# A change to a kernel

A Trainium2 kernel in raw Bass for eight cores. Each change is traced through the code before it is run; then its result is given, and at the end why.

## The inputs

From the reference program:

~~~python
D_MODEL = 2048
BATCH = 4
SEQ = 2048
DEPTH = 1
DEC_BATCH = 128
DEC_SEQ = 1
RWKV_HEADS = 16
HEAD_SIZE = 64
RWKV_WIDTH = RWKV_HEADS * HEAD_SIZE
LORA_RANK = 64
LRU_WIDTH = 1024
LRU_BLOCKS = 16
LRU_BLOCK = LRU_WIDTH // LRU_BLOCKS
CONV_W = 4
LRU_C = 8.0
SHIFT_W = 3 * RWKV_WIDTH + 2 * LORA_RANK
IN_W = SHIFT_W + RWKV_WIDTH + 2 * LRU_WIDTH + 2 * D_MODEL
RMS_EPS = 1e-6
GN_EPS = 1e-5 * HEAD_SIZE
def setup_inputs(seed: int = 0) -> dict:
    key = jax.random.key(seed)
    ks = jax.random.split(key, 32)
    f32 = jnp.float32
    L = DEPTH
    def nrm(k, shape, scale):
        return jax.random.normal(k, shape, f32) * scale
    a_c = jax.random.uniform(ks[26], (L, LRU_WIDTH), f32, minval=0.9, maxval=0.999)
    a_base = a_c ** (1.0 / LRU_C)
    lru_lambda = jnp.log(a_base) - jnp.log1p(-a_base)
    return {
        "x_prompt": nrm(ks[0], (BATCH, SEQ, D_MODEL), 1.0),
        "x_sample": nrm(ks[1], (DEC_BATCH, DEC_SEQ, D_MODEL), 1.0),
        "state_shift": nrm(ks[2], (L, DEC_BATCH, SHIFT_W), 1.0),
        "state_wkv": nrm(ks[3], (L, DEC_BATCH, RWKV_HEADS, HEAD_SIZE, HEAD_SIZE), 0.3),
        "state_conv": nrm(ks[4], (L, DEC_BATCH, CONV_W - 1, LRU_WIDTH), 1.0),
        "state_lru": nrm(ks[5], (L, DEC_BATCH, LRU_WIDTH), 0.5),
        "norm_g": 1.0 + nrm(ks[6], (L, D_MODEL), 0.02),
        "w_in": nrm(ks[7], (L, D_MODEL, IN_W), D_MODEL ** -0.5),
        "rwkv_mu": jax.random.uniform(ks[8], (L, SHIFT_W), f32),
        "w_decay0": jax.random.uniform(ks[9], (L, RWKV_WIDTH), f32, minval=-5.0, maxval=-0.5),
        "w_decay_up": nrm(ks[10], (L, LORA_RANK, RWKV_WIDTH), 0.5 * LORA_RANK ** -0.5),
        "w_iclr0": nrm(ks[11], (L, RWKV_WIDTH), 0.3),
        "w_iclr_up": nrm(ks[12], (L, LORA_RANK, RWKV_WIDTH), LORA_RANK ** -0.5),
        "k_k": 0.85 + nrm(ks[13], (L, RWKV_WIDTH), 0.05),
        "k_a": 1.0 + nrm(ks[14], (L, RWKV_WIDTH), 0.05),
        "r_k": nrm(ks[15], (L, RWKV_HEADS, HEAD_SIZE), 0.1),
        "ln_x_g": 1.0 + nrm(ks[16], (L, RWKV_WIDTH), 0.02),
        "ln_x_b": nrm(ks[17], (L, RWKV_WIDTH), 0.02),
        "w_out_rwkv": nrm(ks[18], (L, RWKV_WIDTH, D_MODEL), RWKV_WIDTH ** -0.5),
        "conv_w": nrm(ks[19], (L, CONV_W, LRU_WIDTH), CONV_W ** -0.5),
        "conv_b": nrm(ks[20], (L, LRU_WIDTH), 0.02),
        "lru_gx_w": nrm(ks[21], (L, LRU_BLOCKS, LRU_BLOCK, LRU_BLOCK), LRU_BLOCK ** -0.5),
        "lru_gx_b": nrm(ks[22], (L, LRU_WIDTH), 0.02),
        "lru_ga_w": nrm(ks[23], (L, LRU_BLOCKS, LRU_BLOCK, LRU_BLOCK), LRU_BLOCK ** -0.5),
        "lru_ga_b": nrm(ks[24], (L, LRU_WIDTH), 0.02),
        "lru_lambda": lru_lambda,
        "w_out_lru": nrm(ks[25], (L, LRU_WIDTH, D_MODEL), LRU_WIDTH ** -0.5),
        "w_out": nrm(ks[27], (L, D_MODEL, D_MODEL), D_MODEL ** -0.5),
        "final_norm_g": 1.0 + nrm(ks[28], (D_MODEL,), 0.02),
    }
~~~

## The kernel

This version passes the check below. Parts that the changes do not touch are left out, as marked.

~~~python
import numpy as np
import concourse.bass as bass
import concourse.mybir as mybir
from concourse.bass_utils import run_bass_kernel_spmd
F32 = mybir.dt.float32
BF16 = mybir.dt.bfloat16
AF = mybir.ActivationFunctionType
ALU = mybir.AluOpType
AX = mybir.AxisListType
NCORES = 8
D = 2048
CW = 1024
INW = 10368
SHW = 3200
PT = 512
NS = 16
NCOL = PT + NS
NCH = 8
G0, MU0, WD0, WI0, KK0, KA0, RK0, LG0, LB0, CW0, CB0, GXB0, GAB0, LAM0, NPV = (
    0, 16, 41, 49, 57, 65, 73, 81, 89, 97, 129, 137, 145, 153, 161)
DSC = 0.6065306597126334
ROWS = [slice(0, 64), slice(64, 128)]
FULL = [False, False, True, True]
SAMP = [False, False, False, True]
RINGS = {"z": [0, 1], "m": [3, 4], "p": [2, 5, 6], "c": [7], "mz": [0, 1, 2], "my": [4, 5, 6], "ms": [3, 7]}
NW = 6
NWO = 11
TILES = [8, 0, 1, 2, 3, 4, 5, 6, 7]
def unit(n):
    return n // 16 * 2 + n % 2, n % 16 // 2
class Plan:
    def __init__(self):
        self.steps = []
        self.bank = {}
        self.fills = [0] * 8
        self.turn = dict.fromkeys(RINGS, 0)
        self.blocks = []
        self.block = {}
        self.last = []
        self.num = {}
        self.count = {}
        self.held = {}
    def fix(self, key, b):
        self.bank.setdefault(key, []).append((b, self.fills[b]))
        self.fills[b] += 1
    def take(self, key, name, n=1, until=None):
        for _ in range(n):
            ring = RINGS[name]
# ... lines 49 to 58 left out
    def use(self, name, where, key):
        if name not in self.block:
            self.block[name] = len(self.blocks)
            self.blocks.append((name, where))
            self.last.append(key)
        self.last[self.block[name]] = key
    def add(self, *st):
# ... lines 66 to 69 left out
        if k in ("z", "rg", "lz", "lg"):
            key = st[:-1]
            if st[-1] == 0:
                self.take(key, "z", until=({"z": "sh", "rg": "rs", "lz": "lc", "lg": "lo"}[k],) + key[1:])
                col = {"z": lambda: st[3] * 8 + st[2], "rg": lambda: 25 + st[2], "lz": lambda: 33 + st[2],
                       "lg": lambda: 41 + st[2]}[k]()
                self.use((k, p // 2) + key[2:], col, key)
            elif st[-1] == 3 and (SAMP[p] or k == "z" and st[3] == 0 and p == 2):
                self.take(key, "m")
        elif k == "z24":
            self.take(st, "z")
            if SAMP[p]:
                self.take(st, "m")
            self.use((k, p // 2), 24, st)
        elif k in ("xt", "xts", "st", "tk", "am", "y1", "lx", "ly", "wv", "ta", "pp", "rt", "y"):
            self.take(st, "p")
        elif k == "lora":
            self.take(st, "m", 4 if SAMP[p] else 2)
        elif k in ("kks", "bos", "pm", "pv"):
            self.take(st, "m", 2 if SAMP[p] else 1)
        elif k == "g":
            self.take(st, "c")
        elif k == "sb":
            self.take(st, "p", 2)
        elif k == "lgate":
            for _ in range(2):
                self.take(st, "p")
                if SAMP[p]:
                    self.take(st, "m")
        elif k in ("mz", "my"):
            self.take(st, k, 2)
            self.take(st, "ms")
            if k == "mz":
                self.use(st, 49 + st[2] * 16 + st[1], st)
        elif k == "ot":
            self.take(st, "ms")
        elif k == "fo":
            for cg in range(4):
                self.fix(st, self.num[st] % 2 * 4 + cg)
        self.steps.append(st)
WEIGHT = {"z": 2, "rg": 2, "lz": 2, "lg": 2, "h": 1.5, "g": 1.5, "y": 2, "kks": 2, "bos": 2, "pm": 3, "pv": 3, "lora": 1,
          "sb": 3}
def merged(*streams):
    rows = []
    for j, x in enumerate(streams):
        w = [0 if st[0] in ("sh", "rs", "lc", "lo") else WEIGHT.get(st[0], 1) for st in x]
        at = mid = 0
        for st, v in zip(x, w):
            mid = (at + v / 2) / sum(w) if v else mid
            rows.append((mid, j, st))
            at += v
    return [st for _, _, st in sorted(rows, key=lambda row: row[:2])]
def quarters(*key):
    return [key + (q,) for q in range(4)]
def part1(n, lb=None):
    out = []
    p, hp = unit(n) if n < 32 else (3, 7)
    if n < 32:
        for g in range(3) if FULL[p] else (1, 2):
            out += quarters("z", p, hp, g) + [("sh", p, hp, g)]
    if lb is not None:
        l = unit(lb)
        out += quarters("lz", *l) + [("lc",) + l]
    if n < 32:
        out += [("lora", p, hp)]
    if lb is not None:
        out += [("lgate",) + l]
    if n < 32:
        out += [("kk", p, hp), ("kks", p, hp), ("cl", p, hp), ("kkr", p, hp), ("av", p, hp), ("km", p, hp)]
        if FULL[p]:
            out += [("bo", p, hp), ("bos", p, hp)]
    if lb is not None:
        out += [("la",) + l]
    if n < 32:
        out += [("ex", p, hp), ("b2", p, hp)]
    if lb is not None:
        out += [("lh",) + l]
        if FULL[l[0]]:
            out += quarters("lg", *l) + [("lo",) + l]
    return out
def part2(n):
    p, hp = unit(n)
    gs = range(2) if FULL[p] else range(1)
    out = [("am", p, hp, 1, g) for g in gs] + [("y1", p, hp)] + [("am", p, hp, 0, g) for g in gs] + [("qa", p, hp)]
    out += [("lx", p, hp, 0, 0), ("ly", p, hp, 0), ("tk", p, hp, 0), ("tk", p, hp, 1)]
    for lev in range(1, 4):
        out += [("lx", p, hp, lev, 0), ("lx", p, hp, lev, 1), ("ly", p, hp, lev)]
        if lev == 1:
            out.append(("wv", p, hp))
    out += [("ly", p, hp, 4), ("lx", p, hp, 4, 0), ("lx", p, hp, 5, 0), ("ta", p, hp, 0), ("ta", p, hp, 1), ("pp", p, hp)]
    return out + ([("rt", p, hp)] if FULL[p] else [])
def chain(n):
    p, hp = unit(n)
    return [("h0", p, hp), ("g", p, hp)] + [("h", p, hp, ch) for ch in range(NCH)]
def post(n):
    p, hp = unit(n)
    out = []
    if SAMP[p]:
        out += [("sb", p, hp, i) for i in range(5)] + [("sy", p, hp)]
    out += [("pm", p, hp)] + quarters("rg", p, hp)
    return out + [("rs", p, hp), ("pv", p, hp), ("pn", p, hp), ("po", p, hp)]
def xstage(p):
    return [("x", p, t) for t in range(4)] + [("xt", p, k) for k in range(16)]
def planned():
    plan = Plan()
    out = xstage(0) + [("z24", 0)] + merged(part1(0), xstage(1)) + [("z24", 1)] + [("st", i) for i in range(5)]
    out += merged(part2(0), part1(1))
    xs = xstage(2) + xstage(3) + [("x", 3, 4), ("xts", 3)]
    for n in range(32):
        p, hp = unit(n)
        share = xs[(n - 1) * len(xs) // 12:n * len(xs) // 12] if 1 <= n <= 12 else []
        if n == 14:
            out.append(("z24", 2))
        if n == 15:
            out.append(("z24", 3))
        out += merged(*[x for x in (chain(n), part2(n + 1) if n < 31 else [], part1(n + 2, n), post(n - 1) if n > 16 else [],
                                    share) if x])
        if FULL[p]:
            out += [("y", p, hp), ("ye", p, hp)]
    out += post(31) + [("fence",)]
    for j in range(16):
        out += [("mz", j, 0), ("mz", j, 1), ("my", j, 0), ("my", j, 1)]
        if j:
            out.append(("ot", j - 1))
    out += [("fo", t) for t in TILES]
    for st in out:
        plan.add(*st)
    return plan
def build():
    nc = bass.Bass("TRN2", target_bir_lowering=False)
    plan = planned()
    pe, act, dve, pool, sp = nc.tensor, nc.scalar, nc.vector, nc.gpsimd, nc.sync
    def din(name, shape):
        return nc.dram_tensor(name, shape, F32, kind="ExternalInput").ap()
    def dout(name, shape):
        return nc.dram_tensor(name, shape, F32, kind="ExternalOutput").ap()
    xprev_d, xown_d = din("xprev", [1024, D]), din("xown", [1024, D])
    xs_d = din("xs", [NS, D])
    flag_d = din("flag", [128, 1])
    sshift_d = din("sshift", [NS, SHW])
    swkv_d = din("swkv", [NS, 16, 64, 64])
    sconv_d = din("sconv", [NS, 3, 1024])
    slru_d = din("slru", [NS, 1024])
    pvec_d = din("pvec", [128, NPV])
    w_in = din("w_in", [INW // 128, 128, D])
    wdu_d = din("wdu", [64, CW])
    wiu_d = din("wiu", [64, CW])
    worw_d = din("worw", [16, 128, CW])
    wolru_d = din("wolru", [16, 128, CW])
    gxw_d = din("gxw", [16, 64, 64])
# ... lines 220 to 233 left out
    def sb(name, shape, dt):
        return nc.sbuf_tensor("s_" + name, shape, dt).__enter__()
    pb = [nc.psum_tensor("pb%d" % i, [128, 512], F32).__enter__() for i in range(8)]
# ... lines 237 to 254 left out
    GXW = sb("GXW", [128, 8, 64], BF16)
    GAW = sb("GAW", [128, 8, 64], BF16)
# ... lines 257 to 273 left out
    SA = sb("SA", [128, NS], F32)
    hlast = sb("hlast", [128, 16, 1], BF16)
    LW = sb("LW", [128, 2 * PT + NS], BF16)
    hTB = sb("hTB", [128, 16, 2 * PT + NS], BF16)
    HA = sb("HA", [128, 16, 2 * PT + NS], BF16)
    hTA = HA
    ORT, OGT = HA[:, 0:8, :], HA[:, 8:16, :]
    HT = [hTA, hTB]
    WB = [sb("WB%d" % i, [128, 16, 128], BF16) for i in range(NW)]
    AN = 25344
    ARENA = sb("ARENA", [128, AN], F32)
    at = [0]
    def carve(nbytes, dt=F32):
        o = at[0]
        at[0] += nbytes // 4
        assert at[0] <= AN, at[0]
        x = ARENA[:, o:o + nbytes // 4]
        return x if dt == F32 else x.bitcast(BF16)
    def blocks(nbytes, *shape):
        x = carve(nbytes, BF16)
        if len(shape) == 2:
            return x.rearrange("p (c l) -> p c l", l=shape[1])
        return x.rearrange("p (w c l) -> p w c l", c=shape[1], l=shape[2])
# ... lines 297 to 299 left out
    at[0] = 0
# ... lines 301 to 303 left out
    DG = carve(NS * 64 * 2, BF16)
    BONb = [carve(NCOL * 2, BF16) for _ in range(4)]
    RTP = [blocks(1024, NCH, 64) for _ in range(2)]
    assert at[0] <= end
    at[0] = end
    Rt, Kt, Vt, CL, AI, KM, T2, T1 = [carve(NCOL * 4) for _ in range(8)]
    RKV = [Rt, Kt, Vt]
# ... lines 311 to 314 left out
    XS = carve(NS * 4)
    XCB = carve(NCOL * 2, BF16)
    ARP = [blocks(2048, NCH, 128) for _ in range(2)]
    KTP, BTP, VBP = [[blocks(1024, NCH, 64) for _ in range(2)] for _ in range(3)]
    states = at[0]
    TOKP = [blocks(3072, 3, NCH, 64) for _ in range(2)]
    AW = blocks(2048, 2, NCH, 64)
    MSKP = [blocks(2048, 2, NCH, 64) for _ in range(2)]
    MSBP = [blocks(2048, 2, NCH, 64) for _ in range(2)]
    XQ = [blocks(2048, 2, NCH, 64) for _ in range(2)]
    YL = [blocks(1024, NCH, 64) for _ in range(2)]
    TAUP = [blocks(2048, 2, NCH, 64) for _ in range(2)]
    PTP = [blocks(1024, NCH, 64) for _ in range(2)]
    HBP = [blocks((NCH + 1) * 128, NCH + 1, 64) for _ in range(2)]
    HD = [carve(64 * 4) for _ in range(2)]
    STIN = [ARENA[0:NS, states + o:states + o + w] for o, w in ((0, SHW), (SHW, 3072), (SHW + 3072, 1024))]
    at[0] = 0
    MT = carve(16 * (2 * PT + NS) * 2, BF16).rearrange("p (j c) -> p j c", j=16)
    WOB = [[blocks(2048, 8, 128) for _ in range(2)] for _ in range(2)]
    GT = [[carve(PT * 4) for _ in range(2)] + [carve(NS * 4)] for _ in range(2)]
    STG = [carve(PT * 4) for _ in range(2)]
    JUNK = [WOB[q // 2][q % 2].rearrange("p a b -> p (a b)").bitcast(F32) for q in range(4)]
    WOUT = [carve(D * 2, BF16) for _ in range(NWO)]
    hflat = hTB[:].rearrange("p a b -> p (a b)").bitcast(F32)
    OUTB = [hflat[:, i * D:(i + 1) * D] for i in range(3)]
    FG = hflat[:, 3 * D:4 * D]
    def pv(off, i):
        return pvec[:, off + i:off + i + 1]
    def c3(t):
        return t[:, 0:PT].rearrange("p (c l) -> p c l", l=64)
    sems = {}
    def s(name):
        if name not in sems:
            sems[name] = nc.alloc_semaphore(name=name)
        return sems[name]
    def room(key, i=0):
        b, u = plan.bank[key][i]
        return s("done%d" % b), u
    def fill(key, i=0):
        return s("full%d" % plan.bank[key][i][0])
    def filled(key, i=0):
        b, u = plan.bank[key][i]
        return s("full%d" % b), u + 1
    def empty(key, i=0):
        return s("done%d" % plan.bank[key][i][0])
    def emptied(key, i=0):
        b, u = plan.bank[key][i]
        return s("done%d" % b), u + 1
    def num(*st):
        return plan.num[st]
    def ps(key, i=0):
        return pb[plan.bank[key][i][0]]
    def nu(p, hp):
        return p // 2 * 16 + hp * 2 + p % 2
    def fu(p, hp):
        return nu(p, hp) - 16
    def before(p, hp, k):
        return unit(nu(p, hp) - k)
    def ocols(p):
        return slice(p % 2 * PT, p % 2 * PT + width(p))
    def parts(p):
        return [slice(0, PT), slice(PT, NCOL)] if SAMP[p] else [slice(0, PT)]
    def width(p):
        return NCOL if SAMP[p] else PT
    def plan_am(p, hp, x):
        return [("am", p, hp, x, g) for g in (range(2) if FULL[p] else range(1))]
    def wslot(k):
        return WB[k % NW]
    def cols(p):
        return slice(p % 2 * PT, p % 2 * PT + PT)
    def program_pool():
# ... lines 386 to 389 left out
        for k, (name, where) in enumerate(plan.blocks):
# ... lines 391 to 409 left out
            if k >= NW:
                pool.wait_ge(*filled(plan.last[k - NW], -1))
            pool.dma_start(out=wslot(k)[:].rearrange("p a b -> p (a b)"), in_=w_in[where]).then_inc(s("wb%d" % (k % NW)), 16)
            if name[0] == "mz":
                j, i = name[1:]
                if j < 2:
                    pool.wait_ge(s("fence"), 3)
                else:
                    pool.wait_ge(*filled(("my", j - 2, i), -1))
# ... lines 419 to 422 left out
        for j in range(NWO, 16):
            k = len(plan.blocks) + j - NWO
            pool.wait_ge(*filled(plan.last[k - NW], -1))
            pool.dma_start(out=wslot(k)[:].rearrange("p a b -> p (a b)"), in_=wout_d[j]).then_inc(s("wb%d" % (k % NW)), 16)
    xload, used = {}, [0, 0]
    for st in plan.steps:
# ... lines 429 to 432 left out
    STP = [(0, 0, 16), (0, 16, 9), (1, 0, 16), (1, 16, 8), (2, 0, 8)]
    OT = [[(shcP[0][:], 25), (hcar[:], 8)], [(convc[:, q, :], 8) for q in range(3)]]
# ... lines 435 to 437 left out
    def ot_dst(i):
        if i < 11:
            g = (i - 4) * 512
            return o_shs[:, g:min(g + 512, SHW)]
        g = (i - 11) % 2 * 512
        return o_lrus[:, g:g + 512] if i < 13 else o_convs[:, 2, g:g + 512]
# ... lines 444 to 447 left out
    def out_load(i):
        t = TILES[i]
        if t < 8:
            sp.dma_start(out=OUTB[i % 3], in_=xrows[2 + t // 4][t % 4 * 128:(t % 4 + 1) * 128, :]).then_inc(
                s("ld_ob%d" % (i % 3)), 16)
        else:
            sp.dma_start(out=OUTB[i % 3][0:NS, :], in_=xs_d[:, :]).then_inc(s("ld_ob%d" % (i % 3)), 16)
    def program_sp():
        sp.dma_start(out=pvec[:], in_=pvec_d[:, :]).then_inc(s("ld_pvec"), 16)
        sp.dma_start(out=flag[:], in_=flag_d[:, :]).then_inc(s("ld_flag"), 16)
        for st in plan.steps:
# ... lines 459 to 478 left out
            elif k == "sb" and st[3] == 0:
                hp = st[2]
                if hp:
                    sp.wait_ge(s("o_wkvs"), 16 * hp)
                    sp.wait_ge(s("sy"), hp)
                else:
                    sp.wait_ge(*emptied(("xts", 3)))
# ... lines 486 to 536 left out
    def program_pe():
        def ready(name):
            kb = plan.block[name]
            pe.wait_ge(s("wb%d" % (kb % NW)), 16 * (kb // NW + 1))
            return wslot(kb)
        def samples(key, i, wt, rhs, kcs=16):
            pe.wait_ge(*room(key, i))
            for kc in range(kcs):
                x = pe.matmul(ps(key, i)[:, 0:NS], lhsT=wt[:, kc, :], rhs=rhs[:, kc, 2 * PT:2 * PT + NS], start=(kc == 0),
                              stop=(kc == kcs - 1))
            x.then_inc(fill(key, i), 1)
        def head_sums(key, p, src, mat):
            for i, c in enumerate(parts(p)):
                pe.wait_ge(*room(key, i))
                pe.matmul(ps(key, i)[:, 0:c.stop - c.start], lhsT=mat[:], rhs=src[:, c], start=True,
                          stop=True).then_inc(fill(key, i), 1)
        def both(n=NCH, first=0):
            return [(ch, ROWS[h2]) for ch in range(first, first + n) for h2 in range(2)]
        pe.wait_ge(s("setup"), 1)
        for st in plan.steps:
# ... lines 557 to 561 left out
            AR, KT, BT, VB, TOK, MSK, MSB, TAU, PT_, RT, HB = [x[u] for x in (
                ARP, KTP, BTP, VBP, TOKP, MSKP, MSBP, TAUP, PTP, RTP, HBP)]
            if k == "fence":
                pe.drain().then_inc(s("fence"), 1)
                pe.wait_ge(s("fence"), 3)
            elif k == "xt":
                kk = st[2]
# ... lines 569 to 623 left out
            elif k == "lora":
                hp = st[2]
                pe.wait_ge(s("lwt"), p + 1)
                if n == 0:
                    pe.wait_ge(s("ld_lw"), 16)
# ... lines 629 to 639 left out
            elif k == "bos":
                pe.wait_ge(s("bo"), fu(p, st[2]) + 1)
                head_sums(st, p, T1, onesblk)
            elif k == "am":
# ... lines 644 to 660 left out
            elif k == "tk":
# ... lines 662 to 664 left out
                elif st[3]:
                    pe.wait_ge(s("shd"), num("sh", p, st[2], 2) + 1)
                pe.wait_ge(*room(st))
                o = ps(st)[:].bitcast(BF16).rearrange("p (w c m) -> p w c m", w=2, m=64)
# ... lines 669 to 673 left out
            elif k == "lx":
                hp, lev, g = st[2:]
                if lev == 0:
                    for x in plan_am(p, hp, 1):
                        pe.wait_ge(*emptied(x))
                    pe.wait_ge(*emptied(("y1", p, hp)))
                else:
                    pe.wait_ge(*emptied(("ly", p, hp, lev - 1)))
                    pe.wait_ge(*emptied(("lx", p, hp, lev - 1, g if 2 <= lev <= 4 else 0)))
                    if lev == 1:
                        pe.wait_ge(s("qa"), n + 1)
                    if lev == 4:
                        pe.wait_ge(*emptied(("lx", p, hp, 3, 1)))
                pe.wait_ge(*room(st))
                xin, y = (MSB if lev == 0 else XQ[lev % 2]), YL[lev % 2]
# ... lines 689 to 701 left out
            elif k == "ly":
                hp, lev = st[2:]
                if lev:
                    pe.wait_ge(*emptied(("ly", p, hp, lev - 1)))
                    for g in range(1 if lev == 1 else 2):
                        pe.wait_ge(*emptied(("lx", p, hp, lev - 1, g)))
                pe.wait_ge(*room(st))
                xin, y = (MSB if lev == 0 else XQ[lev % 2]), YL[lev % 2]
# ... lines 710 to 713 left out
            elif k == "wv":
                for x in plan_am(p, st[2], 0):
                    pe.wait_ge(*emptied(x))
                pe.wait_ge(*emptied(("tk", p, st[2], 1)))
                pe.wait_ge(*room(st))
                for ch, r in both():
# ... lines 720 to 722 left out
            elif k == "ta":
                hp, g = st[2:]
                pe.wait_ge(*emptied(("lx", p, hp, 5, 0)))
                pe.wait_ge(*emptied(("wv", p, hp)))
                pe.wait_ge(*room(st))
                for ch, r in both(4, g * 4):
# ... lines 729 to 731 left out
            elif k == "pp":
                for g in range(2):
                    pe.wait_ge(*emptied(("ta", p, st[2], g)))
                pe.wait_ge(*emptied(("tk", p, st[2], 0)))
                pe.wait_ge(*room(st))
                for ch, r in both():
# ... lines 738 to 746 left out
            elif k == "h":
                hp, ch = st[2:]
                if ch == 0:
                    for g in range(2):
                        pe.wait_ge(*emptied(("ta", p, hp, g)))
                    pe.wait_ge(*emptied(("pp", p, hp)))
                    pe.wait_ge(*room(("g", p, hp)))
                else:
# ... lines 755 to 767 left out
            elif k == "y":
                pe.wait_ge(s("hb"), 7 * n + 7)
                pe.wait_ge(*emptied(("rt", p, st[2])))
                pe.wait_ge(*room(st))
                for ch, r in both():
# ... lines 773 to 784 left out
            elif k == "pm":
                pe.wait_ge(*emptied(("y", p, st[2])))
                if SAMP[p]:
                    pe.wait_ge(s("sy"), st[2] + 1)
                head_sums(st, p, YT, cmat)
            elif k == "pv":
# ... lines 791 to 849 left out
    def program_act():
# ... lines 851 to 855 left out
        for st in plan.steps:
            k = st[0]
            p = st[1] if len(st) > 1 and k not in ("mz", "my", "ot", "fo", "st") else 0
            full, samp, ncol = FULL[p], SAMP[p], width(p)
            n = nu(p, st[2]) if len(st) > 2 and k not in ("mz", "my") else 0
            u = n % 2
            if k == "fence":
                act.drain().then_inc(s("fence"), 1)
                act.wait_ge(s("fence"), 3)
            elif k == "x":
                t, xi = st[2], num(*st)
                b, before_ = xload[st]
                m, dst, c = (128, xn[:, t, :], xi % 8) if t < 4 else (NS, xn[:, 0, :], 0)
                src = (XT0, XT1)[b]
                act.wait_ge(s("ld_x%d" % b), 16 * (before_ + 1))
                if t == 4:
                    act.wait_ge(*filled(("xt", p, 15)))
                elif p:
                    act.wait_ge(*filled(("xt", p - 1, 15)))
                act.activation(out=dst[0:m, :], in_=src[0:m, :], func=AF.Square,
                               accum_out=ssq[0:m, c:c + 1]).then_inc(s("xs"), 1)
                act.wait_ge(s("xs"), xi + 1)
                act.activation(out=tq1[0:m, c:c + 1], in_=ssq[0:m, c:c + 1], func=AF.Ln, scale=1.0 / D,
                               bias=xeps[0:m, 0:1]).then_inc(s("xl"), 1)
                act.wait_ge(s("xl"), xi + 1)
                act.activation(out=rstd[0:m, c:c + 1], in_=tq1[0:m, c:c + 1], func=AF.Exp, scale=-0.5).then_inc(s("xr"), 1)
                act.wait_ge(s("xr"), xi + 1)
                act.activation(out=dst[0:m, :], in_=src[0:m, :], func=AF.Identity,
                               scale=rstd[0:m, c:c + 1]).then_inc(s("xn"), 1)
            elif k in ("z24", "sh"):
                blk = 24 if k == "z24" else st[3] * 8 + st[2]
                key = st if k == "z24" else ("z",) + st[1:]
                dst = T1 if k == "z24" else RKV[st[3]]
                if k == "sh" and n:
                    act.wait_ge(s("b2d"), n)
                    if samp and st[2]:
                        act.wait_ge(s("smp"), st[2])
                if k == "z24" and p >= 2:
                    act.wait_ge(*filled(("lora", p - 2, 7), -1))
                if k == "z24" and p == 3:
                    act.wait_ge(*emptied(("bos", 2, 0)))
                if samp:
                    act.wait_ge(*filled(key, 1))
                    act.copy(out=shiftOutT[:, blk, :], in_=ps(key, 1)[:, 0:NS])
                    act.activation(out=dst[:, PT:NCOL], in_=ps(key, 1)[:, 0:NS], func=AF.Identity,
                                   scale=omu[:, blk:blk + 1])
                act.wait_ge(*filled(key))
                act.activation(out=dst[:, 0:PT], in_=ps(key)[:, 0:PT], func=AF.Identity,
                               scale=omu[:, blk:blk + 1]).then_inc(s("zc24" if k == "z24" else "zc"), 1)
                if k == "z24":
                    act.wait_ge(s("shd24"), p + 1)
                    c = slice(cols(p).start, cols(p).start + ncol)
                    act.activation(out=LW[0:64, c], in_=T1[0:64, 0:ncol], func=AF.Tanh)
                    act.copy(out=LW[64:128, c], in_=T1[64:128, 0:ncol]).then_inc(s("lwt"), 1)
            elif k == "lora":
                hp = st[2]
                i = 0
                for dst, off in ((CL, WD0), (AI, WI0)):
                    for c in parts(p):
                        act.wait_ge(*filled(st, i))
                        if i == 0 and n:
                            act.wait_ge(s("b2d"), n)
                            if samp and hp:
                                act.wait_ge(s("smp"), hp)
                        act.activation(out=dst[:, c], in_=ps(st, i)[:, 0:c.stop - c.start], func=AF.Sigmoid,
                                       bias=pv(off, hp)).then_inc(empty(st, i), 1)
                        i += 1
            elif k == "kk":
                hp = st[2]
                act.wait_ge(s("shd"), num("sh", p, hp, 1) + 1)
                act.activation(out=T2[:, 0:ncol], in_=Kt[:, 0:ncol], func=AF.Square, scale=pv(KK0, hp)).then_inc(
                    s("sq"), 1)
            elif k == "kkr":
                act.wait_ge(*emptied(("kks", p, st[2]), -1))
                act.wait_ge(*emptied(("kks", p, st[2])))
                act.activation(out=T2[:, 0:ncol], in_=T2[:, 0:ncol], func=AF.Ln).then_inc(s("rs1"), 1)
                act.wait_ge(s("rs1"), n + 1)
                act.activation(out=T2[:, 0:ncol], in_=T2[:, 0:ncol], func=AF.Exp, scale=-0.5).then_inc(s("rs"), 1)
            elif k == "av":
                hp = st[2]
                for i in range(len(plan.bank[("lora", p, hp)])):
                    act.wait_ge(*emptied(("lora", p, hp), i))
                act.activation(out=KM[:, 0:ncol], in_=AI[:, 0:ncol], func=AF.Identity, scale=pv(KA0, hp),
                               bias=omka[:, hp:hp + 1]).then_inc(s("t1"), 1)
            elif k == "ex":
                act.wait_ge(s("scan"), n + 1)
                act.activation(out=EPt[:, :, 1:65], in_=c3(CL), func=AF.Exp, scale=-DSC).then_inc(s("ep"), 1)
                act.wait_ge(s("ep"), n + 1)
                act.activation(out=CL[:, 0:PT], in_=CL[:, 0:PT], func=AF.Exp, scale=DSC).then_inc(s("ex"), 1)
            elif k == "b2":
                hp = st[2]
# ... lines 947 to 950 left out
                if samp:
                    SMP = SMP2[:, hp % 3]
                    if hp >= 3:
                        act.wait_ge(s("sy"), hp - 2)
                    act.wait_ge(s("km"), n + 1)
                    act.wait_ge(s("bv"), n + 1)
                    act.wait_ge(s("shd"), num("sh", p, hp, 2) + 1)
                    for i, t_ in enumerate((T2, AI, KM, Rt, Vt)):
                        act.copy(out=SMP[:, i, :], in_=t_[:, PT:NCOL])
                    act.activation(out=SMP[:, 5, :], in_=CL[:, PT:NCOL], func=AF.Exp, scale=-DSC).then_inc(s("smp"), 1)
            elif k == "tk" and st[3] == 0:
                act.wait_ge(*filled(st))
                if n >= 2:
                    q, h = before(p, st[2], 2)
                    act.wait_ge(*(filled(("y", q, h)) if FULL[q] else emptied(("g", q, h))))
                act.copy(out=TOKP[u][:, 0:2, :, :],
                         in_=ps(st)[:].bitcast(BF16).rearrange("p (w c m) -> p w c m", w=2, m=64)).then_inc(empty(st), 1)
# ... lines 968 to 984 left out
            elif k == "h0":
# ... lines 986 to 990 left out
                if n >= 2:
                    q, h = before(p, hp, 2)
                    act.wait_ge(*(filled(("y", q, h)) if FULL[q] else emptied(("g", q, h))))
                if n:
                    act.wait_ge(*emptied(("g",) + before(p, hp, 1)))
# ... lines 996 to 1031 left out
            elif k == "lc":
# ... lines 1033 to 1043 left out
                if n:
                    act.wait_ge(*filled(("lgate",) + before(p, lb, 1), -1))
                act.wait_ge(s("conv"), n + 1)
                if samp:
                    act.copy(out=convT[:, lb, 0, :], in_=XS[:, 0:NS])
                act.copy(out=XCB[:, 0:ncol], in_=XC[:, 0:ncol]).then_inc(s("xcb"), 1)
            elif k == "lgate":
# ... lines 1051 to 1054 left out
                for dst, off in ((GX, GXB0), (GA, GAB0)):
                    for c in parts(p):
                        act.wait_ge(*filled(st, i))
                        act.activation(out=dst[:, c], in_=ps(st, i)[:, 0:c.stop - c.start], func=AF.Sigmoid,
                                       bias=pv(off, lb)).then_inc(empty(st, i), 1)
                        i += 1
            elif k == "la":
                lb = st[2]
                for i in range(len(plan.bank[("lgate", p, lb)])):
                    act.wait_ge(*emptied(("lgate", p, lb), i))
                if n:
                    act.wait_ge(s("hc"), n)
# ... lines 1067 to 1108 left out
    def program_dve():
# ... lines 1110 to 1132 left out
        dve.wait_ge(s("lam"), 1)
        dve.tensor_scalar(out=tq2[:], in0=tq1[:], scalar1=1.0, scalar2=None, op0=ALU.add).then_inc(s("lam"), 1)
        dve.wait_ge(s("lam"), 3)
        dve.tensor_scalar(out=nsp[:], in0=tq1[:], scalar1=-8.0, scalar2=None, op0=ALU.mult)
# ... lines 1137 to 1145 left out
        for st in plan.steps:
# ... lines 1147 to 1151 left out
            AR, MSK, MSB, HB = ARP[u], MSKP[u], MSBP[u], HBP[u]
            if k == "fence":
                dve.wait_ge(s("o_wkvs"), 16 * 8)
                dve.drain().then_inc(s("fence"), 1)
                dve.wait_ge(s("fence"), 3)
            elif k == "st":
                which, g0, m = STP[st[1]]
# ... lines 1159 to 1166 left out
            elif k == "xt":
                dve.wait_ge(*filled(st))
                dve.tensor_scalar(out=HT[p // 2][:, st[2], cols(p)], in0=ps(st)[:].bitcast(BF16)[:, 0:PT],
                                  scalar1=pv(G0, st[2]), scalar2=None, op0=ALU.mult).then_inc(empty(st), 1)
                if p == 1 and st[2] == 15:
                    for kk in range(13, 16):
                        dve.wait_ge(*emptied(("xt", p, kk)))
                    dve.tensor_copy(out=hlast[:], in_=hTA[:, :, 2 * PT - 1:2 * PT]).then_inc(s("hlast"), 1)
            elif k == "xts":
# ... lines 1176 to 1185 left out
            elif k in ("z24", "sh"):
# ... lines 1187 to 1194 left out
                if k == "sh" and st[3] == 2:
                    VB = VBP[u].rearrange("p c l -> p (c l)")
                    if n >= 2:
                        dve.wait_ge(*filled(("tk",) + before(p, st[2], 2) + (1,)))
                    if not full:
                        dst = VB
                if k == "z24":
                    dve.wait_ge(s("zc24"), p + 1)
                else:
                    dve.wait_ge(s("zc"), num(*st) + 1)
                if k == "sh" and st[3] == 0 and p == 2:
                    dve.wait_ge(*filled(key, 1))
                    dve.tensor_copy(out=here[:, blk:blk + 1], in_=ps(key, 1)[:, 0:1]).then_inc(empty(key, 1), 1)
                dve.scalar_tensor_tensor(out=dst[:, 1:PT], in0=ps(key)[:, 0:PT - 1], scalar=pv(MU0, blk), in1=src[:, 1:PT],
                                         op0=ALU.mult, op1=ALU.add)
                dve.tensor_copy(out=after[:, blk:blk + 1], in_=ps(key)[:, PT - 1:PT]).then_inc(empty(key), 1)
                if k == "sh" and st[3] == 0 and p == 2:
                    dve.wait_ge(*emptied(key, 1))
                if samp:
                    dve.scalar_tensor_tensor(out=dst[:, PT:NCOL], in0=shiftT[:, blk, :], scalar=pv(MU0, blk),
                                             in1=dst[:, PT:NCOL], op0=ALU.mult, op1=ALU.add).then_inc(empty(key, 1), 1)
                dve.scalar_tensor_tensor(out=dst[:, 0:1], in0=here[:, blk:blk + 1], scalar=mu0,
                                         in1=src[:, 0:1], op0=ALU.mult, op1=ALU.add).then_inc(
                                             s("shd24" if k == "z24" else "shd"), 1)
                if k == "sh" and st[3] == 2 and full:
                    dve.wait_ge(s("shd"), num(*st) + 1)
                    dve.tensor_copy(out=VB, in_=Vt[:, 0:PT]).then_inc(s("vb"), 1)
            elif k == "kks":
                for i, c in enumerate(parts(p)):
                    dve.wait_ge(*filled(st, i))
                    dve.tensor_scalar(out=T2[:, c], in0=ps(st, i)[:, 0:c.stop - c.start], scalar1=1e-24, scalar2=None,
                                      op0=ALU.max).then_inc(empty(st, i), 1)
            elif k == "av":
                hp = st[2]
                dve.wait_ge(s("rs"), n + 1)
                dve.scalar_tensor_tensor(out=T2[:, 0:ncol], in0=Kt[:, 0:ncol], scalar=nkk[:, hp:hp + 1],
                                         in1=T2[:, 0:ncol], op0=ALU.mult, op1=ALU.mult).then_inc(s("av"), 1)
                dve.wait_ge(s("t1"), n + 1)
                dve.wait_ge(s("av"), n + 1)
                dve.scalar_tensor_tensor(out=AI[:, 0:ncol], in0=T2[:, 0:ncol], scalar=-1.0, in1=AI[:, 0:ncol],
                                         op0=ALU.mult, op1=ALU.mult).then_inc(s("bv"), 1)
            elif k == "km":
                dve.tensor_tensor(out=KM[:, 0:ncol], in0=Kt[:, 0:ncol], in1=KM[:, 0:ncol], op=ALU.mult).then_inc(
                    s("km"), 1)
            elif k == "bo":
                hp = st[2]
                dve.wait_ge(s("km"), n + 1)
                if hp == 0:
                    dve.wait_ge(s("lwt"), p + 1)
                dve.scalar_tensor_tensor(out=T1[:, 0:ncol], in0=Rt[:, 0:ncol], scalar=pv(RK0, hp), in1=KM[:, 0:ncol],
                                         op0=ALU.mult, op1=ALU.mult).then_inc(s("bo"), 1)
            elif k == "bos":
                for i, c in enumerate(parts(p)):
                    dve.wait_ge(*filled(st, i))
                    dve.tensor_tensor(out=BONb[n % 4][:, c], in0=ps(st, i)[:, 0:c.stop - c.start], in1=Vt[:, c],
                                      op=ALU.mult).then_inc(empty(st, i), 1)
            elif k == "cl":
                for i in range(len(plan.bank[("lora", p, st[2])])):
                    dve.wait_ge(*emptied(("lora", p, st[2]), i))
                dve.tensor_tensor_scan(out=CL[:, 0:PT], data0=segmask[:], data1=CL[:, 0:PT], initial=0.0,
                                       op0=ALU.mult, op1=ALU.add).then_inc(s("scan"), 1)
            elif k == "b2":
                hp = st[2]
                dve.wait_ge(s("ep"), n + 1)
                dve.wait_ge(s("bv"), n + 1)
                dve.wait_ge(s("km"), n + 1)
                dve.tensor_tensor(out=AR[:, :, 0:64], in0=c3(T2), in1=EPt[:, :, 0:64], op=ALU.mult)
                if full:
                    dve.tensor_tensor(out=AR[:, :, 64:128], in0=c3(Rt), in1=EPt[:, :, 1:65], op=ALU.mult)
                dve.wait_ge(s("ex"), n + 1)
                dve.tensor_tensor(out=BTP[u], in0=c3(AI), in1=c3(CL), op=ALU.mult)
                dve.tensor_tensor(out=KTP[u], in0=c3(KM), in1=c3(CL), op=ALU.mult).then_inc(s("b2d"), 1)
            elif k == "am":
                x, g = st[3:]
                dst = (MSK, MSB)[x]
                dve.wait_ge(*filled(st))
                if n == 0:
                    dve.wait_ge(s("masks"), 16)
                    dve.wait_ge(s("masksY"), 16)
                if n >= 2 and g == 0:
                    q, h = before(p, st[2], 2)
                    if FULL[q]:
                        dve.wait_ge(*filled(("y", q, h)))
                if full:
                    dve.tensor_tensor(out=dst[:, :, g * 4:(g + 1) * 4, :],
                                      in0=ps(st)[:].rearrange("p (w a m) -> p w a m", w=2, m=64),
                                      in1=mask2[:].unsqueeze(2).broadcast_to([128, 2, 4, 64]), op=ALU.mult).then_inc(empty(st), 1)
                else:
                    dve.tensor_tensor(out=dst[:, 0, :, :], in0=ps(st)[:].rearrange("p (a m) -> p a m", m=64),
                                      in1=mask2[:, 0, :].unsqueeze(1).broadcast_to([128, NCH, 64]), op=ALU.mult).then_inc(empty(st), 1)
            elif k == "y1":
                dve.wait_ge(*filled(st))
                dve.tensor_tensor(out=YL[0], in0=ps(st)[:].rearrange("p (a m) -> p a m", m=64),
                                  in1=maskY[:].unsqueeze(1).broadcast_to([128, NCH, 64]), op=ALU.mult).then_inc(empty(st), 1)
            elif k == "qa":
                for x in plan_am(p, st[2], 1):
                    dve.wait_ge(*emptied(x))
                dve.tensor_tensor(out=XQ[1][:, 1, :, :], in0=MSB[:, 0, :, :],
                                  in1=I2[:].unsqueeze(1).broadcast_to([128, NCH, 64]), op=ALU.add).then_inc(s("qa"), 1)
            elif k == "tk" and st[3] == 1:
                dve.wait_ge(*filled(st))
                if n >= 2:
                    q, h = before(p, st[2], 2)
                    dve.wait_ge(*(filled(("y", q, h)) if FULL[q] else emptied(("g", q, h))))
                x = ps(st)[:].bitcast(BF16).rearrange("p (w c m) -> p w c m", w=2, m=64)
                dve.tensor_copy(out=TOKP[u][:, 2, :, :], in_=x[:, 0, :, :])
# ... lines 1301 to 1332 left out
            elif k == "sb":
                hp, i5 = st[2:]
                SMP = SMP2[:, hp % 3]
# ... lines 1336 to 1368 left out
                elif i5 == 4:
                    dve.tensor_reduce(out=YT[:, PT:NCOL], in_=T3, axis=AX.X, op=ALU.add).then_inc(s("sy"), 1)
            elif k == "pm":
                for i, c in enumerate(parts(p)):
# ... lines 1373 to 1380 left out
            elif k == "po":
# ... lines 1382 to 1386 left out
                for i in range(len(parts(p))):
                    dve.wait_ge(*emptied(("rg",) + st[1:], i))
                dve.wait_ge(s("yb"), f + 1)
                dve.scalar_tensor_tensor(out=ORT[:, hp, ocols(p)], in0=YT[:, 0:ncol], scalar=pv(LB0, hp),
# ... lines 1391 to 1450 left out
            elif k == "lo":
                lb = st[2]
                for i in range(len(parts(p))):
                    dve.wait_ge(*emptied(("lg",) + st[1:], i))
                dve.tensor_tensor(out=OGT[:, lb, ocols(p)], in0=E2t[:, 0:ncol], in1=SG[:, 0:ncol], op=ALU.mult).then_inc(
                    s("og"), 1)
# ... lines 1457 to 1506 left out
_CACHE = {}
def _pvec(inp):
    def colz(v):
        v = np.asarray(v, np.float32).reshape(-1)
        return v.reshape(-1, 128).T
    parts = [colz(inp["norm_g"][0]), colz(inp["rwkv_mu"][0]), colz(inp["w_decay0"][0]), colz(inp["w_iclr0"][0]),
             colz(inp["k_k"][0]), colz(inp["k_a"][0]), colz(inp["r_k"][0]), colz(inp["ln_x_g"][0]),
             colz(inp["ln_x_b"][0]), colz(inp["conv_w"][0]), colz(inp["conv_b"][0]), colz(inp["lru_gx_b"][0]),
             colz(inp["lru_ga_b"][0]), colz(inp["lru_lambda"][0])]
    pv = np.ascontiguousarray(np.concatenate(parts, axis=1), dtype=np.float32)
    assert pv.shape == (128, NPV), pv.shape
    return pv
def _blocks(w, rows, cols):
    w = np.asarray(w, np.float32)
    a, b = w.shape[0] // (rows * 128), w.shape[1] // cols
    w = w.reshape(a, rows, 128, b, cols).transpose(0, 3, 2, 1, 4)
    return np.ascontiguousarray(w.reshape(a, b, 128, rows * cols))
def kernel(**inp):
# ... lines 1525 to 1551 left out
    R = res.results
# ... lines 1553 to 1566 left out
~~~

## The check

Each version is built for the chip and then run in the instruction-level simulator with its race detector on. The run must end, and the outputs must be finite and agree with the reference within bounds. A version can fail by a data race, a semaphore race, a deadlock, NaN or inf, wrong values, a read of memory that it has not written, or a refusal by the build. The simulator fills memory that was never written with NaN and refuses most reads of bytes that still belong to an earlier tile.

## Change 1, to the kernel above

~~~diff
--- before.py
+++ after.py
@@ -109,84 +109,63 @@
         self.steps.append(st)
 WEIGHT = {"z": 2, "rg": 2, "lz": 2, "lg": 2, "h": 1.5, "g": 1.5, "y": 2, "kks": 2, "bos": 2, "pm": 3, "pv": 3, "lora": 1,
           "sb": 3}
-def merged(*streams):
-    rows = []
-    for j, x in enumerate(streams):
-        w = [0 if st[0] in ("sh", "rs", "lc", "lo") else WEIGHT.get(st[0], 1) for st in x]
-        at = mid = 0
-        for st, v in zip(x, w):
-            mid = (at + v / 2) / sum(w) if v else mid
-            rows.append((mid, j, st))
-            at += v
-    return [st for _, _, st in sorted(rows, key=lambda row: row[:2])]
+LANES = {"z": (-2.0, -1.55), "e": (-1.55, -1.06), "t": (-1.0, -0.04), "h": (0.0, 0.94), "p": (1.0, 1.95),
+         "lz": (0.0, 0.2), "lc": (0.2, 0.45), "le": (0.5, 0.75), "lg": (0.7, 0.9)}
+def lane(steps, name, n):
+    first, last = LANES[name]
+    w = [0 if st[0] in ("sh", "rs", "lc", "lo") else WEIGHT.get(st[0], 1) for st in steps]
+    out, done, mid = [], 0, first
+    for st, v in zip(steps, w):
+        mid = first + (last - first) * (done + v / 2) / max(sum(w), 1) if v else mid
+        out.append((n + mid, st))
+        done += v
+    return out
 def quarters(*key):
     return [key + (q,) for q in range(4)]
-def part1(n, lb=None):
-    out = []
-    p, hp = unit(n) if n < 32 else (3, 7)
-    if n < 32:
-        for g in range(3) if FULL[p] else (1, 2):
-            out += quarters("z", p, hp, g) + [("sh", p, hp, g)]
-    if lb is not None:
-        l = unit(lb)
-        out += quarters("lz", *l) + [("lc",) + l]
-    if n < 32:
-        out += [("lora", p, hp)]
-    if lb is not None:
-        out += [("lgate",) + l]
-    if n < 32:
-        out += [("kk", p, hp), ("kks", p, hp), ("cl", p, hp), ("kkr", p, hp), ("av", p, hp), ("km", p, hp)]
-        if FULL[p]:
-            out += [("bo", p, hp), ("bos", p, hp)]
-    if lb is not None:
-        out += [("la",) + l]
-    if n < 32:
-        out += [("ex", p, hp), ("b2", p, hp)]
-    if lb is not None:
-        out += [("lh",) + l]
-        if FULL[l[0]]:
-            out += quarters("lg", *l) + [("lo",) + l]
-    return out
-def part2(n):
+def unit_steps(n):
     p, hp = unit(n)
-    gs = range(2) if FULL[p] else range(1)
-    out = [("am", p, hp, 1, g) for g in gs] + [("y1", p, hp)] + [("am", p, hp, 0, g) for g in gs] + [("qa", p, hp)]
-    out += [("lx", p, hp, 0, 0), ("ly", p, hp, 0), ("tk", p, hp, 0), ("tk", p, hp, 1)]
+    full = FULL[p]
+    gs = range(2) if full else range(1)
+    z = []
+    for g in range(3) if full else (1, 2):
+        z += quarters("z", p, hp, g) + [("sh", p, hp, g)]
+    e = [("lora", p, hp), ("kk", p, hp), ("kks", p, hp), ("cl", p, hp), ("kkr", p, hp), ("av", p, hp), ("km", p, hp)]
+    if full:
+        e += [("bo", p, hp), ("bos", p, hp)]
+    e += [("ex", p, hp), ("b2", p, hp)]
+    t = [("am", p, hp, 1, g) for g in gs] + [("y1", p, hp)] + [("am", p, hp, 0, g) for g in gs] + [("qa", p, hp)]
+    t += [("lx", p, hp, 0, 0), ("ly", p, hp, 0), ("tk", p, hp, 0), ("tk", p, hp, 1)]
     for lev in range(1, 4):
-        out += [("lx", p, hp, lev, 0), ("lx", p, hp, lev, 1), ("ly", p, hp, lev)]
+        t += [("lx", p, hp, lev, 0), ("lx", p, hp, lev, 1), ("ly", p, hp, lev)]
         if lev == 1:
-            out.append(("wv", p, hp))
-    out += [("ly", p, hp, 4), ("lx", p, hp, 4, 0), ("lx", p, hp, 5, 0), ("ta", p, hp, 0), ("ta", p, hp, 1), ("pp", p, hp)]
-    return out + ([("rt", p, hp)] if FULL[p] else [])
-def chain(n):
-    p, hp = unit(n)
-    return [("h0", p, hp), ("g", p, hp)] + [("h", p, hp, ch) for ch in range(NCH)]
-def post(n):
-    p, hp = unit(n)
-    out = []
-    if SAMP[p]:
-        out += [("sb", p, hp, i) for i in range(5)] + [("sy", p, hp)]
-    out += [("pm", p, hp)] + quarters("rg", p, hp)
-    return out + [("rs", p, hp), ("pv", p, hp), ("pn", p, hp), ("po", p, hp)]
+            t.append(("wv", p, hp))
+    t += [("ly", p, hp, 4), ("lx", p, hp, 4, 0), ("lx", p, hp, 5, 0), ("ta", p, hp, 0), ("ta", p, hp, 1), ("pp", p, hp)]
+    h = [("h0", p, hp), ("g", p, hp)] + [("h", p, hp, ch) for ch in range(NCH)]
+    b = []
+    if full:
+        t += [("rt", p, hp)]
+        h += [("y", p, hp), ("ye", p, hp)]
+        if SAMP[p]:
+            b += [("sb", p, hp, i) for i in range(5)] + [("sy", p, hp)]
+        b += [("pm", p, hp)] + quarters("rg", p, hp)
+        b += [("rs", p, hp), ("pv", p, hp), ("pn", p, hp), ("po", p, hp)]
+    out = lane(z, "z", n) + lane(e, "e", n) + lane(t, "t", n) + lane(h, "h", n) + lane(b, "p", n)
+    out += lane(quarters("lz", p, hp) + [("lc", p, hp)], "lz", n) + lane([("lgate", p, hp)], "lc", n)
+    out += lane([("la", p, hp), ("lh", p, hp)], "le", n)
+    return out + (lane(quarters("lg", p, hp) + [("lo", p, hp)], "lg", n) if full else [])
 def xstage(p):
     return [("x", p, t) for t in range(4)] + [("xt", p, k) for k in range(16)]
 def planned():
     plan = Plan()
-    out = xstage(0) + [("z24", 0)] + merged(part1(0), xstage(1)) + [("z24", 1)] + [("st", i) for i in range(5)]
-    out += merged(part2(0), part1(1))
+    z0 = LANES["z"][0]
+    rows = [(-9 + i / 32, st) for i, st in enumerate(xstage(0) + [("z24", 0)])]
+    rows += [(z0 + i / 32, st) for i, st in enumerate(xstage(1) + [("z24", 1)] + [("st", i) for i in range(5)])]
     xs = xstage(2) + xstage(3) + [("x", 3, 4), ("xts", 3)]
+    rows += [(1 + 12 * i / len(xs), st) for i, st in enumerate(xs)]
+    rows += [(14 + z0 - 0.01, ("z24", 2)), (15 + z0 - 0.01, ("z24", 3))]
     for n in range(32):
-        p, hp = unit(n)
-        share = xs[(n - 1) * len(xs) // 12:n * len(xs) // 12] if 1 <= n <= 12 else []
-        if n == 14:
-            out.append(("z24", 2))
-        if n == 15:
-            out.append(("z24", 3))
-        out += merged(*[x for x in (chain(n), part2(n + 1) if n < 31 else [], part1(n + 2, n), post(n - 1) if n > 16 else [],
-                                    share) if x])
-        if FULL[p]:
-            out += [("y", p, hp), ("ye", p, hp)]
-    out += post(31) + [("fence",)]
+        rows += unit_steps(n)
+    out = [st for _, st in sorted(rows, key=lambda row: row[0])] + [("fence",)]
     for j in range(16):
         out += [("mz", j, 0), ("mz", j, 1), ("my", j, 0), ("my", j, 1)]
         if j:
~~~

### Trace

1. The hunks, in order.
 - `merged` is replaced by `LANES` and `lane`: host-side plan order only. No buffer or semaphore is touched directly.
 - `part1`, `part2`, `chain` and `post` become `unit_steps`. The step tuples are the same and each gets a time `n + mid`.
 - `planned` builds one sorted list `rows`. It places `xstage(0)`, `xstage(1)`, `z24` 0 to 3, `st` and `xs` at explicit times.
 - The order of `plan.add` therefore changes. That changes PSUM bank turns (`take`), fill numbers, weight-slot order (`use`) and the order in which PE, ACT, DVE and SP walk `plan.steps`.

2. Does `lane` keep the order inside one unit? Python's sort is stable with `key=lambda row: row[0]`, and `mid` never decreases. `sh`, with weight 0, takes the `mid` of the preceding `z` quarter and stays behind it. For unit 0, z runs from -2.0 to -1.55, e from -1.55 to -1.06, t from -1.0 to -0.04 and h from 0 to 0.94. Order within a unit holds.

3. Start of the list. `xstage(0)` and `z24` 0 are 21 rows from -9 to -8.375. `xstage(1)` holds rows -2.0 to -1.406, and `z24` 1 is at i=20, which is -1.375. Unit 1 is p=1, and its z starts at -1.0, after every `xt` of p=1. Its `lora` is past -0.55 and needs `lwt` at 2, supplied by `z24` 1. Closed.

4. Do the `st` steps collide with the areas they borrow? `STIN` lies at `states`, over TOKP and later carves. The `st` rows are -1.34 to -1.22, and the first t lane is at -1.0. ARP, KTP, BTP and VBP, which the e lane of unit 0 writes, are carved before `states`. No overlap in plan order.

5. Can three accumulations need the two z banks at once? At unit time T, `lz` runs at fractions 0.025 to 0.175, z at 0 to 0.45, `rg` for p=2 at 0.2375 to 0.594, `rg` for p=3 at 0.594 to 0.772 and `lg` at 0.725 to 0.875. At most two groups overlap at any fraction. `take` is partly left out, so its reaction to a third cannot be read, but no third arises here.

6. Single-buffered RKV, T2, AI and KM: unit n's e lane ends at n-1.06, and unit n+1's z starts at n-1.0. ACT still has `act.wait_ge(s("b2d"), n)` at `sh` and at `lora`. Closed by that wait.

7. Weight slots, NW = 6. In the second half a pair uses three z blocks, `lz`, `lg` and `rg`, six per two units. The `rg` block starts at T+1.24 and ends near T+2.77. The next one, six blocks on, starts at T+3.24. The last use precedes the reuse, so `pool.wait_ge(*filled(plan.last[k - NW], -1))` can be met.

8. The `xs` rows: 42 entries at 1 + 12i/42. `xt` (2,15) is i=19, at 6.43. `xt` (3,15) is i=39, at 12.14, and `xts` is i=41, at 12.71. So the data for `z24` 2 and `z24` 3 can be ready at the times in step 9.

9. The times of `z24` 2 and 3. The line is `rows += [(14 + z0 - 0.01, ("z24", 2)), (15 + z0 - 0.01, ("z24", 3))]` with z0 = -2.0, giving 11.99 and 12.99. `unit(16)` is (2, 0), whose z lane begins at 14.0. Unit 14 is (0, 7), with z from 12.0 and e from 12.45. In the old list `z24` 2 stood at loop trip 14, after `part1(14)` and `part1(15)` had been emitted at trips 12 and 13. Now `z24` 2 precedes both. Does any wait in `z24` need a later step?

10. ACT in `z24` has `if k == "z24" and p >= 2: act.wait_ge(*filled(("lora", p - 2, 7), -1))`. For p=2 it wants PE's fill of `lora` (0, 7), unit 14, at 12.45 or later. PE is a separate stream, so could it run ahead?
 - `z24` 2 takes one z bank, and unit 14 takes two more (g = 1 and 2) before its `lora`.
 - Three takes on banks 0 and 1 make at least one of them reuse a bank of this group.
 - Those banks are emptied by DVE: `dve.tensor_copy(out=after[:, blk:blk + 1], ...).then_inc(empty(key), 1)`. DVE first does `dve.wait_ge(s("zc24"), p + 1)`, or waits on `zc` for `sh`.
 - `zc24` reaches 3, and the later `zc` counts arrive, only from ACT after the wait on `lora`.
 PE's own z wait lies in omitted lines. If PE waits for room as its printed steps do, it stops before `lora` (0, 7), and ACT, DVE and PE form a cycle.

11. The same question for `z24` 3 needs only printed lines. ACT has `if k == "z24" and p == 3: act.wait_ge(*emptied(("bos", 2, 0)))`. `bos` (2,0) is in unit 16's e lane, between 14.45 and 14.94. `z24` 3 is at 12.99.
 - The increment is DVE's: the `bos` step ends `op=ALU.mult).then_inc(empty(st, i), 1)`.
 - DVE walks the same list and meets `z24` 3 first, where it does `dve.wait_ge(s("zc24"), p + 1)`, that is 4.
 - `zc24` rises once per `z24` step, from ACT's second activation, which follows the wait on `bos`. Before it the count is 3.
 So ACT waits for DVE's step at about 14.8, and DVE cannot leave 12.99 without ACT.

12. Could the `done` count be met by other increments? `emptied` asks for u + 1 on that bank. Fills on a bank are numbered in plan order and each is emptied once, so u + 1 is reached only with that fill's own emptying. No other fill stands in for it.

13. Do the remaining places fail sooner? `lgate` is at n+0.325, `lc` at n+0.175, and `la`/`lh` between 0.5 and 0.75. `lc` waits on the previous `lgate` fill, which is earlier in the list. `y` and `ye` close the h lane, and the `sb` group begins at n+1.0. `tk` of unit n reuses its half after `y` or `g` of n-2, which lies earlier. None of these waits points forward.

14. Weighing. Two waits were written for a list where `z24` 2 and 3 follow units 14, 15 and the `bos` of unit 16, and both now point at later steps. Step 11 is certain on every schedule and does not depend on omitted lines; step 10 probably stops the run one unit earlier. Each halts the kernel with finite data and no unordered access in the printed code up to that point. The forecast is a deadlock around list time 12.

Verdict before the run: it deadlocks (chance of passing: 4 in 100).

### Result

The version deadlocked.

~~~text
DeadlockException: Deadlock detected!
simulate(): machine quiescent with 5 timeline(s) still parked — deadlock:
  Core 0: PE waits for ACT, ACT waits for PE.
  Core 0: PE is stuck at I-9030 (EventSemaphore, just before kernel.py:590): done0 (Sem159) is 21 and must be >= 22. ACT I-29479 (Activation, kernel.py:1064) would add 1, but comes 505 instructions after I-28974, where ACT is stuck; 79 more instructions would add to it.
  Core 0: ACT is stuck at I-28974 (EventSemaphore, just before kernel.py:882): full4 (Sem118) is 21 and must be >= 22. PE I-9338 (Matmult, kernel.py:613) would add 1, but comes 308 instructions after I-9030, where PE is stuck; 136 more instructions would add to it.
  Core 0: PL is stuck at I-111 (EventSemaphore, just before kernel.py:391): full4 (Sem118) is 21 and must be >= 23. PE I-9338 (Matmult, kernel.py:613) would add 1, but comes 308 instructions after I-9030, where PE is stuck; 136 more instructions would add to it.
  Core 0: SP is stuck at I-391 (EventSemaphore, just before kernel.py:465): done2 (Sem135) is 131 and must be >= 138. ACT I-29005 (Activation, kernel.py:1037) would add 1, but comes 31 instructions after I-28974, where ACT is stuck; 232 more instructions would add to it.
  Core 0: DVE is stuck at I-33445 (EventSemaphore, just before kernel.py:1187): zc24 (Sem182) is 2 and must be >= 3. ACT I-28976 (Activation, kernel.py:882) would add 1, but comes 2 instructions after I-28974, where ACT is stuck; 1 more instruction would add to it.
~~~

## Trying a fix

Step 10: ACT's wait for full4 at 22 is on `lora` (0, 7), PE likely seeks a z bank at done0 22, and DVE lacks zc24 3. Step 11 follows for `z24` 3. Both need their old places. `ye` also overtakes the previous `po`; its lane is shortened.

~~~diff
--- before.py
+++ after.py
@@ -110,5 +110,5 @@
 WEIGHT = {"z": 2, "rg": 2, "lz": 2, "lg": 2, "h": 1.5, "g": 1.5, "y": 2, "kks": 2, "bos": 2, "pm": 3, "pv": 3, "lora": 1,
           "sb": 3}
-LANES = {"z": (-2.0, -1.55), "e": (-1.55, -1.06), "t": (-1.0, -0.04), "h": (0.0, 0.94), "p": (1.0, 1.95),
+LANES = {"z": (-2.0, -1.55), "e": (-1.55, -1.06), "t": (-1.0, -0.04), "h": (0.0, 0.94), "p": (1.0, 1.9),
          "lz": (0.0, 0.2), "lc": (0.2, 0.45), "le": (0.5, 0.75), "lg": (0.7, 0.9)}
 def lane(steps, name, n):
@@ -163,5 +163,5 @@
     xs = xstage(2) + xstage(3) + [("x", 3, 4), ("xts", 3)]
     rows += [(1 + 12 * i / len(xs), st) for i, st in enumerate(xs)]
-    rows += [(14 + z0 - 0.01, ("z24", 2)), (15 + z0 - 0.01, ("z24", 3))]
+    rows += [(16 + z0 - 0.01, ("z24", 2)), (17 + z0 - 0.01, ("z24", 3))]
     for n in range(32):
         rows += unit_steps(n)
~~~

`z24` 2 at 13.99 follows unit 15's e lane and precedes unit 16's z; `z24` 3 at 14.99 follows `bos` (2, 0) and precedes unit 17. With p ending at 1.9, `po` comes by 1.886, before the next `ye` at 1.913, so YT keeps its old order. At most two z groups stay open, and six weight slots still suffice. The main risk is a left-out wait in the second half that the first deadlock hid. Chance of passing: 72 in 100.

The patched version passed the check.

The run confirms that the two moved `z24` steps cure the deadlock in the simulator (the patched version was not run on a chip). Every printed wait stays, and no wait is added. The old places are more than the printed waits ask: on the early side, these are met if `z24` 2 follows `lora` (0, 7), and `z24` 3 follows `lora` (1, 7) and `bos` (2, 0). The patch gives up only the earlier `z24` places and part of the p lane. The p hunk was not tested alone: `ye` does overtake `po` in the failing list, but that `ye` writes YT is a guess at left-out lines, which `pm`'s wait supports.

## Why change 1 failed

The rule is from the code: PE, ACT and DVE each walk one list in order, so a wait on a later step is met only if the engine that raises it can reach that step without the waiter.

Before the change, `planned` appended `("z24", 2)` at trip 14 and `("z24", 3)` at trip 15, ahead of that trip's `merged` group. `part1(14)` and `part1(15)` were in the list before trip 14, and `part1(16)` before trip 15, so the steps behind the ACT waits came first.

A chip would hang as well: the Trainium skill's page on debugging hangs lists unsatisfiable semaphore waits as a cause (not run).

The trace in hindsight. Step 10 decided it, for `z24` 2. One detail is false: step 4 has the e lane of unit 0 write VBP, but DVE writes it in the z lane, in `sh` with g = 2 (`if not full:` `dst = VB`). VBP is carved before `states`, so the finding of step 4 stands. Step 10 omitted `lz` of unit 12, which also takes one z bank, at 12.025; that does not weaken it.

It rested on PE's left-out wait for z room. That PE is parked on done0 settles that PE waits, though not the exact bank's owner.

Step 11's second cycle was never reached (not run), although step 14 ranked it as certain. It follows from printed lines. Step 11 left out that ACT's first wait at `z24` 3, on `lora` (1, 7) in unit 15's e lane at 13.45 or later, also pointed forward. The patched version keeps the `bos` wait and passes with `z24` 3 at 14.99, behind `bos` (2, 0), so the wait itself was sound. Step 5 leaned on the partly omitted `take`.

Step 13 placed `ye` at the end of the h lane but did not compare it with the previous unit's `po`, which the first kernel always put before it. Whether that order alone would fail was not tested.

To carry over. When a shared step list that several engines walk in order is re-sorted, compare each moved step's waits with the new list times of the steps that raise them, and follow any wait that points forward through the other engines.
